# A change to a kernel

A Trainium2 kernel in Tile. Each change is traced through the code before it is run; then its result is given, and at the end why.

## The inputs

From the reference program:

~~~python
D_MODEL = 1024
BATCH = 1
SEQ = 1024
DEPTH = 1
SSM_GROUP = 16
SSM_WIDTH = D_MODEL // 2
SSM_GROUPS = SSM_WIDTH // SSM_GROUP
SSM_STATE = 64
CONV_WIDTH = D_MODEL
CONV_K = 3
D_FF = 4 * D_MODEL
NORM_EPS = 1e-6
DT_MIN = 1e-3
DT_MAX = 1e-1
SPLIT_SIZES = (SSM_WIDTH, CONV_WIDTH, CONV_WIDTH, CONV_WIDTH, D_MODEL, D_MODEL)
IN_COLS = sum(SPLIT_SIZES)
SPLIT_POINTS = tuple(int(v) for v in np.cumsum(SPLIT_SIZES)[:-1])
kernel_name = "hybrid_s5_shortconv_gated_block"
~~~

The reference program's inputs, by name, type and shape:

~~~text
x: float32 [1, 1024, 1024]
norm_mix_g: float32 [1, 1024]
w_in: float32 [1, 1024, 5632]
b_in: float32 [1, 5632]
lam_re: float32 [1, 32, 64]
lam_im: float32 [1, 32, 64]
log_dt: float32 [1, 32]
ssm_b_re: float32 [1, 32, 64, 16]
ssm_b_im: float32 [1, 32, 64, 16]
ssm_c_re: float32 [1, 32, 16, 64]
ssm_c_im: float32 [1, 32, 16, 64]
ssm_d: float32 [1, 512]
w_glu_a: float32 [1, 512, 1024]
w_glu_b: float32 [1, 512, 1024]
conv_w: float32 [1, 3, 1024]
conv_b: float32 [1, 1024]
w_conv_out: float32 [1, 1024, 1024]
w_out: float32 [1, 1024, 1024]
norm_mlp_g: float32 [1, 1024]
w_ff1: float32 [1, 1024, 4096]
w_ff2: float32 [1, 4096, 1024]
norm_final_g: float32 [1024]
~~~

## The kernel

This version passes the check below. Parts that the changes do not touch are left out, as marked.

~~~python
import math
from contextlib import ExitStack
import concourse.bass as bass
import concourse.tile as tile
from concourse import mybir
from concourse._compat import with_exitstack
from concourse.masks import make_identity
F32 = mybir.dt.float32
F32R = mybir.dt.float32r
I32 = mybir.dt.int32
AF = mybir.ActivationFunctionType
ALU = mybir.AluOpType
P = 128
D = 1024
S = 1024
HALF = 512
EPS = 1e-6
MAGIC = 12582912.0
NQ = 16
CH = 4
NC = S // CH
DFF = 4096
LAST = 256
PREPARE = 20.0
N_WARM = 9
BESIDE = {"u": 0.4, "val": 0.62, "cg": 0.25, "bg": 0.38, "co": 0.28, "gs": 0.5, "gc": 0.5, "glu": 0.3}
C_LRE, C_LIM, C_LDT, C_DSK, C_BIN, C_G1, C_G2, C_GF, C_CW, C_CB = 0, 16, 32, 48, 64, 108, 116, 124, 132, 156
N_PAR = 164
@with_exitstack
def block_kernel(ctx, tc, x_t, par, ssm, w_u, win, wco, wglu, wo, w1, w2, out):
    nc = tc.nc
    V, A, G, T = nc.vector, nc.scalar, nc.gpsimd, nc.tensor
    cpool = ctx.enter_context(tc.tile_pool(name="cpool", bufs=1))
    wpool = ctx.enter_context(tc.tile_pool(name="wpool", bufs=2))
    tpool = ctx.enter_context(tc.tile_pool(name="tpool", bufs=6))
    apool = ctx.enter_context(tc.tile_pool(name="apool", bufs=34))
    psum = ctx.enter_context(tc.tile_pool(name="psum", bufs=8, space=bass.MemoryType.PSUM))
    def unit(name, dt=F32):
        return apool.tile([P, S], dt, tag="u", name=name)
    def half(name, dt=F32):
        return tpool.tile([P, HALF], dt, tag="t", name=name)
    def bank(name):
        return psum.tile([P, HALF], F32, tag="b", name=name)
    HS = [slice(0, HALF), slice(HALF, S)]
    pt = cpool.tile([P, N_PAR], F32, name="pt")
    ident = cpool.tile([P, P], F32, name="ident")
    ones32 = cpool.tile([P, P], F32, name="ones32")
    mhalf = cpool.tile([P, P], F32R, name="mhalf")
    def col(c):
        return pt[:, c:c + 1]
    stream = []
    raws, parts = {}, {}
    def w_load(n):
        if n < len(stream) and n not in raws:
            r = wpool.tile([P, 8, P], F32, tag="wr", bufs=2, name=f"wr{n}")
            nc.sync.dma_start(r, stream[n])
            raws[n] = r
    def w_split(n):
        if n < len(stream):
            r = raws.pop(n)
            hi = wpool.tile([P, 8, P], F32R, tag="wh", name=f"wh{n}")
            lo = wpool.tile([P, 8, P], F32R, tag="wl", name=f"wl{n}")
            A.activation(hi, r, AF.Copy)
            V.tensor_sub(lo, r, hi.bitcast(F32))
            parts[n] = (hi, lo)
    beside = []
    clock = {"pe": 0.0, "credit": 0.0, "job": None}
    def start(gen):
        beside.append([gen, 0.0])
    def draw():
        moved = True
        while moved and clock["credit"] > 0:
            moved = False
            for item in list(beside):
                if item[1] > clock["pe"] or clock["credit"] <= 0:
                    continue
                moved = True
                took = next(item[0], None)
                if took is None:
                    beside.remove(item)
                elif took < 0:
                    item[1] = clock["pe"] - took
                else:
                    clock["credit"] -= took
        clock["credit"] = min(clock["credit"], 1.0)
    def drain():
        while beside:
            clock["pe"] += 1.0
            clock["credit"] = 1.0
            draw()
    def last_split(n):
        w_load(n)
        r = raws.pop(n)
        hi = unit(f"lwh{n}", F32R).rearrange("p (k m) -> p k m", k=8)
        lo = unit(f"lwl{n}", F32R).rearrange("p (k m) -> p k m", k=8)
        A.activation(hi, r, AF.Copy)
        V.tensor_sub(lo, r, hi.bitcast(F32))
        parts[n] = (hi, lo)
    def products(ps, w, idx, xs, cols, start=True, stop=True):
        wh, wl = w
        n = len(idx)
        for i, (j, (xh, xl)) in enumerate(zip(idx, xs)):
            T.matmul(ps, wh[:, j, :], xh[:, cols], start=start and i == 0, stop=False)
            T.matmul(ps, wh[:, j, :], xl[:, cols], start=False, stop=False)
            T.matmul(ps, wl[:, j, :], xh[:, cols], start=False, stop=stop and i == n - 1)
            t = 3 * 0.216 * (cols.stop - cols.start) / HALF
            clock["pe"] += t
            clock["credit"] += BESIDE.get(clock["job"], 0.0) * t
            if i % 4 == 3 or i == n - 1:
                draw()
    conv_out_after = {2: 0, 4: 1, 6: 2}
    order = [("u", 3)]
    for i in range(8):
        order.append(("val", i))
        if i in conv_out_after:
            r = conv_out_after[i]
            order += [("co", r, 0), ("co", r, 1)]
        order += [("cg", i), ("bg", i)]
    order += [("gs", 0), ("co", 3, 0), ("co", 3, 1)]
    order += [("gc", i) for i in range(8)]
    order += [("gs", i) for i in range(1, 8)]
    order += [("glu", i) for i in range(8)]
    order += [("wo", i) for i in range(8)]
    n_slab = DFF // (4 * P)
    order += [("f1", i) for i in range(5)]
    for s in range(n_slab - 1):
        order += [("f2", s, g) for g in range(4)]
        order += [("f1", f) for f in range(4 * s + 5, min(4 * s + 9, 4 * n_slab))]
    base = {"u": 0, "bg": 4, "cg": 12, "val": 20, "gs": 28, "gc": 36}
    for job in order:
        k = job[0]
        if k in base:
            stream.append(win[base[k] + job[1]])
        elif k == "co":
            stream.append(wco[2 * job[1] + job[2]])
        elif k == "glu":
            stream.append(wglu[job[1]])
        elif k == "wo":
            stream.append(wo[job[1]])
        elif k == "f1":
            stream.append(w1[job[1]])
        else:
            stream.append(w2[4 * job[1] + job[2]])
    n_main = len(stream)
    stream += [w2[4 * (n_slab - 1) + g] for g in range(4)]
    V.memset(ones32, 1.0)
    V.tensor_scalar(mhalf, ones32, -0.5, None, op0=ALU.mult)
    warm = unit("warm", F32R)[:, :HALF]
    V.tensor_scalar(warm, ones32[:, 0:1].to_broadcast([P, HALF]), 0.0, None, op0=ALU.mult)
    make_identity(nc, ident)
    w0 = {}
    xr = []
    for k in range(8):
        if k in (0, 1) or k % 2 == 0:
            n = 1 if k < 2 else 2
            w = []
            for nm, dt in (("r", F32), ("h", F32R), ("l", F32R)):
                w.append(unit(f"w0{nm}{k}", dt)[:, :3 * P * n])
            for i in range(n):
                w0[k + i] = (w, i * 3 * P)
            nc.sync.dma_start(w[0].rearrange("p (k m) -> p k m", k=n), w_u[:, k:k + n, :])
        t = unit(f"xr{k}")
        if k == 0:
            nc.sync.dma_start(pt, par)
            for h in range(2):
                nc.sync.dma_start(t[:, HS[h]], x_t[0:P, HS[h]])
        else:
            nc.sync.dma_start(t, x_t[k * P:(k + 1) * P, :])
        xr.append(t)
    for n in range(2):
        w_load(n)
    cvs = ctx.enter_context(ExitStack())
    spool = cvs.enter_context(tc.tile_pool(name="spool", bufs=1))
    swork = cvs.enter_context(tc.tile_pool(name="swork", bufs=12))
    xg = []
    sq = unit("sq")
    def add_square(k):
        if k == 0:
            A.activation(sq, xr[k], AF.Square)
        else:
            A.activation(xr[k], xr[k], AF.Square)
            V.tensor_add(sq, sq, xr[k])
    for k in range(8):
        xh, xl = unit(f"xh{k}", F32R), unit(f"xl{k}", F32R)
        (wr, wh, wl), o = w0[k]
# ... lines 186 to 197 left out
    U = [None] * 4
    ut = [None] * 4
    def evac_u(b, ps):
        ut[b] = unit(f"ut{b}")
        for h in range(2):
            V.tensor_mul(ut[b][:, HS[h]], ps[h], rstd[:, HS[h]])
    def cut_u():
        for b in range(4):
            u = unit(f"U{b}").rearrange("p (q c) -> p q c", q=4)
            tv = ut[b].rearrange("p (c j) -> p j c", j=CH)
            for q in range(4):
                for j in range(CH):
                    o, i = u[32 * j:32 * j + 32, q, :], tv[32 * q:32 * q + 32, j, :]
                    bias = pt[32 * q:32 * q + 32, C_BIN + b:C_BIN + b + 1]
                    if (q + j) % 2:
                        A.activation(o, i, AF.Identity, bias=bias)
                    else:
                        V.tensor_scalar(o, i, bias, None, op0=ALU.add)
                yield 0.6
            U[b] = u
    names = {}
    scratch = {"used": 0}
    def sp(name, w=NQ):
        if name not in names:
            if name in ("th", "tl", "mags"):
                names[name] = spool.tile([P, w], F32, name=f"sp_{name}")
            else:
                o = scratch["used"]
                scratch["used"] = o + w
                names[name] = scratch["t"][:, o:o + w]
        return names[name]
    bc_raw = spool.tile([P, 4, NQ, 16], F32, name="bc_raw")
    bbr = spool.tile([P, NQ, 16], F32, name="bbr")
    bbi = spool.tile([P, NQ, 16], F32, name="bbi")
    asc_r = spool.tile([P, NQ, 5], F32, name="asc_r")
    asc_i = spool.tile([P, NQ, 5], F32, name="asc_i")
    dsc_r = spool.tile([P, NQ, 4], F32, name="dsc_r")
    dsc_i = spool.tile([P, NQ, 4], F32, name="dsc_i")
    iota = spool.tile([P, NC], F32, name="iota")
    Bk = spool.tile([P, 2, 2, P], F32, name="Bk")
    Vk2 = [spool.tile([P, 2, 2, 160], F32, name=f"Vk{i}") for i in range(2)]
    Mk2 = [spool.tile([P, 2, P], F32, name=f"Mk{i}") for i in range(2)]
    WT = spool.tile([P, 2, 2, P], F32, name="WT")
    def rint(dst, src):
        V.tensor_scalar(dst, src, MAGIC, MAGIC, op0=ALU.add, op1=ALU.subtract)
    class E:
        tensor_scalar = G.tensor_scalar
        tensor_copy = G.tensor_copy
        def scalar_tensor_tensor(out, a, scalar, b, op0, op1):
            t = sp("product", 2 * NQ)[:, :out.shape[1]]
            G.tensor_scalar(t, a, scalar, None, op0=op0)
            G.tensor_tensor(out, t, b, op=op1)
        def tensor_mul(out, a, b):
            G.tensor_tensor(out, a, b, op=ALU.mult)
        def tensor_add(out, a, b):
            G.tensor_tensor(out, a, b, op=ALU.add)
        def tensor_sub(out, a, b):
            G.tensor_tensor(out, a, b, op=ALU.subtract)
        def rint(out, a):
            G.tensor_scalar(out, a, MAGIC, MAGIC, op0=ALU.add, op1=ALU.subtract)
    def exp_into(dst, src, w, nm):
        x, k, r, p, k1 = (sp(f"e{nm}{i}", w) for i in range(5))
        i1, i2 = (sp(f"e{nm}{i}", w).bitcast(I32) for i in (5, 6))
# ... lines 261 to 278 left out
        ii = unit("iota_i").bitcast(I32)[:, :NC]
        G.iota(ii, pattern=[[1, NC]], base=0, channel_multiplier=0)
# ... lines 281 to 284 left out
        den, t3 = sp("den"), sp("t3")
# ... lines 286 to 298 left out
        t1, t2 = sp("t1"), sp("t2")
# ... lines 300 to 332 left out
        E.tensor_scalar(t1, k, 0.25, None, op0=ALU.mult)
        E.rint(t1, t1)
        E.scalar_tensor_tensor(m, t1, -4.0, k, op0=ALU.mult, op1=ALU.add)
        E.tensor_scalar(t1, m, 0.0, 2.0, op0=ALU.max, op1=ALU.mult)
# ... lines 337 to 392 left out
        E.tensor_scalar(t2, rh, c2l, None, op0=ALU.mult)
        E.scalar_tensor_tensor(t2, rl, 2.0 / math.pi, t2, op0=ALU.mult, op1=ALU.add)
        E.tensor_scalar(t1, rh, c2h, None, op0=ALU.mult)
# ... lines 396 to 401 left out
    def sh(name):
        return swork.tile([P, HALF], F32, tag="sh", name=name)
    def u_of(qq):
        return U[qq // 4][:, qq % 4, :]
    def ssm_step(s):
        q = slice(2 * s, 2 * s + 2)
        Vk, Mk = Vk2[s % 2], Mk2[s % 2]
        if s == 0:
            yield -PREPARE
        def outer(n, ar_, ai_, xr_, xi_, dst, first):
            w = 2 * n * 16
            ba = lambda z: z[:, q, :].unsqueeze(3).to_broadcast([P, 2, n, 16])
# ... lines 414 to 441 left out
        V.tensor_scalar(f, a1, 0.25, None, op0=ALU.add)
# ... lines 443 to 447 left out
        A.activation(sn, a1, AF.Sin, scale=two_pi)
        A.activation(cs, f, AF.Sin, scale=two_pi)
# ... lines 450 to 465 left out
        pr, pi = bank(f"psxr{s}"), bank(f"psxi{s}")
# ... lines 467 to 487 left out
        yr, t2 = sh(f"yr{s}"), sh(f"t2{s}")
# ... lines 489 to 497 left out
        py = bank(f"psy{s}")
# ... lines 499 to 524 left out
    ssm_params()
    def inv_rms(ps, sums, nm):
        w = sums[0].shape[-1]
        n = w // P
        for j in range(n):
            for i, t in enumerate(sums):
                T.matmul(
                    ps[:, j:j + 1], t[:, j * P:(j + 1) * P], ones32[:, 0:1], start=i == 0, stop=i == len(sums) - 1
                )
        t = half(f"{nm}v")
        v, y, z = (t[:, 8 * i:8 * i + n] for i in range(3))
        V.tensor_scalar(v, ps[:, :n], 1.0 / D, EPS, op0=ALU.mult, op1=ALU.add)
        A.activation(z, v, AF.Sqrt)
        V.reciprocal(y, z)
        V.tensor_mul(z, y, y)
        V.tensor_mul(z, z, v)
        V.scalar_tensor_tensor(y, z, 3.0, y, op0=ALU.subtract, op1=ALU.mult)
        if n <= 2:
            d = half(f"{nm}d")[:, :w]
            V.scalar_tensor_tensor(
                d.rearrange("p (j t) -> p j t", j=n), ident.unsqueeze(1).to_broadcast([P, n, P]), -0.5,
                y.unsqueeze(2).to_broadcast([P, n, P]), op0=ALU.mult, op1=ALU.mult,
            )
            yield
            T.matmul(ps, ones32, d, start=True, stop=True)
            yield
            return
        hi = t[:, 32:32 + n].bitcast(F32R)
        V.tensor_copy(hi, y)
        V.tensor_sub(z, y, hi.bitcast(F32))
        ds = []
        for i, src in enumerate((hi.bitcast(F32), z)):
            d = half(f"{nm}d{i}", F32R)[:, :w]
            V.tensor_mul(
                d.rearrange("p (j t) -> p j t", j=n),
                ident.unsqueeze(1).to_broadcast([P, n, P]),
                src.unsqueeze(2).to_broadcast([P, n, P]),
            )
            ds.append(d)
        yield
        for i, d in enumerate(ds):
            T.matmul(ps, mhalf, d, start=i == 0, stop=i == 1)
        yield
# ... lines 568 to 572 left out
    for k in range(8):
        xh, xl = xg[k]
        (wr, wh, wl), o = w0[k]
# ... lines 576 to 583 left out
        for h in range(2):
            for e in range(3):
                wc = slice(o + e * P, o + (e + 1) * P)
                c = HS[h]
                T.matmul(ps0[e][h], wh[:, wc], xh[:, c], start=k == 0, stop=False)
                T.matmul(ps0[e][h], wh[:, wc], xl[:, c], start=False, stop=False)
                T.matmul(ps0[e][h], wl[:, wc], xh[:, c], start=False, stop=k == 7)
    w_split(0)
    w_load(2)
    for e in range(3):
        evac_u(e, ps0[e])
    zz = [None] * 4
    def ssm_z():
        for b in range(4):
            zt = late.tile([P, S], F32, tag="l", name=f"zt{b}")
            zv = zt.rearrange("p (c j) -> p j c", j=CH)
            for q in range(4):
                for j in range(CH):
                    o, i = zv[32 * q:32 * q + 32, j, :], U[b][32 * j:32 * j + 32, q, :]
                    if (q + j) % 2:
                        A.activation(o, i, AF.Copy, scale=0.5)
                    else:
                        V.tensor_scalar(o, i, 0.5, None, op0=ALU.mult)
                yield 0.4
            zh = late.tile([P, S], F32R, tag="l", name=f"zh{b}")
            zl = late.tile([P, S], F32R, tag="l", name=f"zl{b}")
            yield -2.0
            A.activation(zh, zt, AF.Copy)
            yield -2.0
            V.tensor_sub(zl, zt, zh.bitcast(F32))
            zz[b] = (zh, zl)
            yield 1.1
    vg = [None] * 8
    Y = [None] * 8
    gs = [None] * 8
    merged = [None] * 8
    hg = [None] * 8
    h = [None] * 8
    h2 = {}
    cur = {}
    late = None
    ssum = None
    def in_proj(n):
        ps = [bank(f"ps{n}_{i}") for i in range(2)]
        for i in range(2):
            products(ps[i], parts[n], range(8), xg, HS[i])
        return ps
    xres = {}
    def load_xres(i):
        xres[i] = late.tile([P, S], F32, tag="l", name=f"xres{i}")
        nc.sync.dma_start(xres[i], x_t[i * P:(i + 1) * P, :])
    for n in range(n_main):
        job = order[n]
        k, i = job[0], job[1]
        clock["job"] = k
        if (k, i) == ("glu", 7):
            load_xres(0)
        elif k == "wo" and i < 7:
            load_xres(i + 1)
        w_load(n + 2)
        w_split(n + 1)
        w_load(n + 3)
        w = parts.get(n)
        if k == "gs" and i == 1:
            drain()
            cvs.close()
            late = ctx.enter_context(tc.tile_pool(name="late", bufs=10))
            start(ssm_z())
        if k == "glu" and i == 0:
            drain()
        if k in base:
            ps = in_proj(n)
        elif k == "co":
            ps = []
            for ii in range(4):
                for hh in range(2):
                    p = bank(f"pc{n}_{ii}_{hh}")
                    products(p, w, [2 * ii, 2 * ii + 1], vg[2 * i:2 * i + 2], HS[hh])
                    o = 4 * job[2] + ii
                    if i == 0:
                        if hh == 0:
                            Y[o] = unit(f"Y{o}")
                        A.activation(Y[o][:, HS[hh]], p, AF.Copy)
                    else:
                        V.tensor_add(Y[o][:, HS[hh]], p, Y[o][:, HS[hh]])
        elif k == "glu":
            ps = []
            for hh in range(2):
                for ab in (1, 0):
                    p = bank(f"pg{n}_{ab}_{hh}")
                    products(p, w, range(4 * ab, 4 * ab + 4), zz, HS[hh])
                    ps.append(p)
        elif k in ("wo", "f1"):
            src = merged if k == "wo" else hg
            ps = [bank(f"pw{n}_{hh}") for hh in range(2)]
            for hh in range(2):
                products(ps[hh], w, range(8), src, HS[hh])
                if n == n_main - 1 and hh == 0:
                    last_split(n_main + 1)
                if k == "f1" and i == 0 and hh == 0:
                    pr = [bank(f"pr2{h}") for h in range(2)]
                    steps = [inv_rms(pr[h], [ssum[:, HS[h]]], f"n{h}") for h in range(2)]
                    for g in steps:
                        next(g)
        elif k == "f2":
            g = job[2]
            for ii in range(2):
                e = 2 * g + ii
                for hh in range(2):
                    p = bank(f"pf{n}_{ii}_{hh}")
                    products(p, w, range(4 * ii, 4 * ii + 4), [h2[4 * i + c] for c in range(4)], HS[hh])
                    V.tensor_add(h[e][:, HS[hh]], p, h[e][:, HS[hh]])
        if k == "u":
            evac_u(i, ps)
            start(cut_u())
            start(ssm_step(0))
        elif k == "val":
            cur["v"] = []
            for hh in range(2):
                t, t2 = half(f"v1_{n}_{hh}"), half(f"v2_{n}_{hh}")
                V.tensor_mul(t, ps[hh], rstd[:, HS[hh]])
                A.activation(t2, t, AF.Identity, bias=col(C_BIN + base[k] + i))
                cur["v"].append(t2)
        elif k == "cg":
            vp = spool.tile([P, S + 2], F32, tag="vp", name=f"vp{i}")
            V.memset(vp[:, 0:2], 0.0)
            for hh in range(2):
                t = half(f"c1_{n}_{hh}")
                V.tensor_mul(t, ps[hh], rstd[:, HS[hh]])
                V.scalar_tensor_tensor(
                    vp[:, 2 + hh * HALF:2 + (hh + 1) * HALF], t, col(C_BIN + base[k] + i), cur["v"][hh],
                    op0=ALU.add, op1=ALU.mult,
                )
            cur["o"] = []
            for hh in range(2):
                o = half(f"cv{i}_{hh}")
                c0 = hh * HALF
                A.activation(
                    o, vp[:, c0:c0 + HALF], AF.Identity, scale=col(C_CW + i), bias=col(C_CB + i)
                )
                for tap in (1, 2):
                    V.scalar_tensor_tensor(
                        o, vp[:, c0 + tap:c0 + tap + HALF], col(C_CW + 8 * tap + i), o,
                        op0=ALU.mult, op1=ALU.add,
                    )
                cur["o"].append(o)
        elif k == "bg":
            vh, vl = unit(f"vh{i}", F32R), unit(f"vl{i}", F32R)
            for hh in range(2):
                t = half(f"b1_{n}_{hh}")
                t2 = half(f"b2_{n}_{hh}")
                V.tensor_mul(t, ps[hh], rstd[:, HS[hh]])
                V.scalar_tensor_tensor(
                    t2, t, col(C_BIN + base[k] + i), cur["o"][hh], op0=ALU.add, op1=ALU.mult
                )
                A.activation(vh[:, HS[hh]], t2, AF.Copy)
                V.tensor_sub(vl[:, HS[hh]], t2, vh[:, HS[hh]].bitcast(F32))
            vg[i] = (vh, vl)
        elif k in ("gs", "gc"):
            if k == "gs":
                gs[i] = unit(f"gs{i}")
            for hh in range(2):
                t = half(f"g1_{n}_{hh}")
                V.tensor_mul(t, ps[hh], rstd[:, HS[hh]])
                b = col(C_BIN + base[k] + i)
                if k == "gs":
                    A.activation(gs[i][:, HS[hh]], t, AF.Sigmoid, bias=b)
                else:
                    t2 = half(f"g2_{n}_{hh}")
                    A.activation(t2, t, AF.Sigmoid, bias=b)
                    V.tensor_mul(Y[i][:, HS[hh]], Y[i][:, HS[hh]], t2)
        elif k == "glu":
            mh, ml = unit(f"mh{i}", F32R), unit(f"ml{i}", F32R)
            for hh in range(2):
                pb, pa = ps[2 * hh], ps[2 * hh + 1]
                t, t2 = half(f"s1_{n}_{hh}"), half(f"s2_{n}_{hh}")
                A.activation(t, pb, AF.Sigmoid)
                V.tensor_mul(t2, pa, t)
                V.tensor_mul(t2, t2, gs[i][:, HS[hh]])
                V.tensor_add(t2, t2, Y[i][:, HS[hh]])
                A.activation(mh[:, HS[hh]], t2, AF.Copy)
                V.tensor_sub(ml[:, HS[hh]], t2, mh[:, HS[hh]].bitcast(F32))
            merged[i] = (mh, ml)
        elif k == "wo":
            h[i] = late.tile([P, S], F32, tag="l", name=f"h{i}")
            hh_, hl_ = unit(f"hh{i}", F32R), unit(f"hl{i}", F32R)
            for hh in range(2):
                c = HS[hh]
                V.tensor_add(h[i][:, c], ps[hh], xres[i][:, c])
                A.activation(hh_[:, c], h[i][:, c], AF.Copy, scale=col(C_G2 + i))
                V.scalar_tensor_tensor(
                    hl_[:, c], h[i][:, c], col(C_G2 + i), hh_[:, c].bitcast(F32),
                    op0=ALU.mult, op1=ALU.subtract,
                )
                if i == 0:
                    if hh == 0:
                        ssum = unit("ssum")
                    A.activation(ssum[:, c], h[i][:, c], AF.Square)
                else:
                    t = half(f"sq_{n}_{hh}")
                    A.activation(t, h[i][:, c], AF.Square)
                    V.tensor_add(ssum[:, c], ssum[:, c], t)
            hg[i] = (hh_, hl_)
        elif k == "f1":
            if i == 0:
                r2 = unit("r2")
                for hh in range(2):
                    next(steps[hh])
                    A.activation(r2[:, HS[hh]], pr[hh], AF.Copy)
            fh, fl = unit(f"fh{i}", F32R), unit(f"fl{i}", F32R)
            for hh in range(2):
                t, t2 = half(f"f1_{n}_{hh}"), half(f"f2_{n}_{hh}")
                V.scalar_tensor_tensor(t, ps[hh], 0.0, r2[:, HS[hh]], op0=ALU.max, op1=ALU.mult)
                V.tensor_mul(t2, t, t)
                A.activation(fh[:, HS[hh]], t2, AF.Copy)
                V.tensor_sub(fl[:, HS[hh]], t2, fh[:, HS[hh]].bitcast(F32))
            h2[i] = (fh, fl)
            if n == n_main - 1:
                last_split(n_main + 2)
                last_split(n_main + 3)
    last = n_slab - 1
    fw = [parts[n_main + g] for g in range(4)]
    xs = [h2[4 * last + c] for c in range(4)]
    def finish(c0, sums, hf):
        p = bank(f"pz{c0}")[:, :LAST]
        g = inv_rms(p, sums, f"z{c0}")
        yield
        next(g)
        yield
        yield
        next(g)
        for i in range(4):
            t = hf[i // 2][:, 2 * (i % 2):2 * (i % 2) + 2, :]
            V.tensor_mul(t, t, p.unsqueeze(1).to_broadcast([P, 2, LAST]))
            o = out[i * 2 * P:(i + 1) * 2 * P, c0:c0 + LAST]
            nc.sync.dma_start(o.rearrange("(e p) t -> p e t", p=P), t)
            if i % 2:
                yield
    pend = None
    for c0 in range(0, S, LAST):
        c = slice(c0, c0 + LAST)
        sums = unit(f"sums{c0}")[:, :LAST]
        hf = [unit(f"hf{c0}_{i}").rearrange("p (e t) -> p e t", e=4) for i in range(2)]
        squares = []
        for e in range(8):
            p = bank(f"pl{c0}_{e}")[:, :LAST]
            products(p, fw[e // 2], range(4 * (e % 2), 4 * (e % 2) + 4), xs, c)
            t = hf[e // 4][:, e % 4, :]
            V.tensor_add(t, p, h[e][:, c])
            sq_e = half(f"zs{c0}_{e}")[:, :LAST] if e else sums
            A.activation(sq_e, t, AF.Square)
            squares.append(sq_e)
            if e < 6:
                A.activation(t, t, AF.Copy, scale=col(C_GF + e))
            if e > 1:
                V.tensor_add(sums, sums, squares[e - 1])
            if pend:
                next(pend, None)
        for e in (6, 7):
            t = hf[1][:, e - 4, :]
            A.activation(t, t, AF.Copy, scale=col(C_GF + e))
        pend = finish(c0, [sums, squares[7]], hf)
    for _ in pend:
        pass
def _layout(x, norm_mix_g, w_in, b_in, lam_re, lam_im, log_dt, ssm_b_re, ssm_b_im, ssm_c_re, ssm_c_im,
            ssm_d, w_glu_a, w_glu_b, conv_w, conv_b, w_conv_out, w_out, norm_mlp_g, w_ff1, w_ff2,
            norm_final_g):
    import numpy as np
    c = np.ascontiguousarray
    x0 = x[0]
    def state(a):
        return a.reshape(NQ, 2, 64).transpose(1, 2, 0).reshape(P, NQ)
    def chan(a):
        return a.reshape(-1, P).T
    dt = np.broadcast_to(log_dt[0].reshape(NQ, 2).T[:, None, :], (2, 64, NQ)).reshape(P, NQ)
    dsk = np.broadcast_to(ssm_d[0].reshape(NQ, 32).T[None], (CH, 32, NQ)).reshape(P, NQ)
    par = np.concatenate(
        [state(lam_re[0]), state(lam_im[0]), dt, dsk, chan(b_in[0]), chan(norm_mix_g[0]), chan(norm_mlp_g[0]),
         chan(norm_final_g)] + [chan(conv_w[0, t]) for t in range(3)] + [chan(conv_b[0])], axis=1)
    b4 = [a[0].reshape(NQ, 2, 64, 16).transpose(1, 2, 0, 3).reshape(P, 256) for a in (ssm_b_re, ssm_b_im)]
    c4 = [a[0].reshape(NQ, 2, 16, 64).transpose(1, 3, 0, 2).reshape(P, 256) for a in (ssm_c_re, ssm_c_im)]
    def blocks(w):
        return c(w.reshape(w.shape[0] // P, P, w.shape[1] // P, P).transpose(2, 1, 0, 3))
    win = blocks(w_in[0])
    co = w_conv_out[0].reshape(4, 2, P, 2, 4, P).transpose(0, 3, 2, 4, 1, 5).reshape(8, P, 8, P)
    gl = np.stack([w_glu_a[0], w_glu_b[0]]).reshape(2, 4, P, 8, P).transpose(3, 2, 0, 1, 4).reshape(8, P, 8, P)
    f2 = w_ff2[0].reshape(8, 4, P, 4, 2, P).transpose(0, 3, 2, 4, 1, 5).reshape(32, P, 8, P)
    return {
        "x_t": c(x0.T), "par": c(par), "ssm": c(np.concatenate(b4 + c4, axis=1)),
        "w_u": c(win[:3].transpose(1, 2, 0, 3).reshape(P, 8, 3 * P)), "win": win, "wco": c(co), "wglu": c(gl),
        "wo": blocks(w_out[0]), "w1": blocks(w_ff1[0]), "w2": c(f2),
    }
def kernel(**inputs):
    import numpy as np
    import concourse.bacc as bacc
    from concourse.bass_utils import run_bass_kernel_spmd
    arrays = _layout(**{k: np.asarray(v) for k, v in inputs.items()})
    nc = bacc.Bacc("TRN2", target_bir_lowering=False, num_devices=1, dynamic_dma_scratch_size=1024)
    aps = {
        k: nc.dram_tensor(f"in_{k}", a.shape, mybir.dt.from_np(a.dtype), kind="ExternalInput").ap()
        for k, a in arrays.items()
    }
    out = nc.dram_tensor("out_t", (D, S), F32, kind="ExternalOutput").ap()
    with tile.TileContext(nc) as tc, tc.manual_schedule():
        block_kernel(tc, *aps.values(), out)
    r = run_bass_kernel_spmd(nc, [{f"in_{k}": a for k, a in arrays.items()}], core_ids=[0])
    return np.ascontiguousarray(r.results[0]["out_t"].T).reshape(1, S, D)
~~~

## The check

Each version is built for the chip and then run in the instruction-level simulator with its race detector on. The run must end, and the outputs must be finite and agree with the reference within bounds. A version can fail by a data race, a semaphore race, a deadlock, NaN or inf, wrong values, a read of memory that it has not written, or a refusal by the build. The simulator fills memory that was never written with NaN and refuses most reads of bytes that still belong to an earlier tile. Tile gives a tile its slot at its first write; tiles of one tag take their slots in the order in which the code first writes them, while other ready work may be reordered; a deadlock over slots is found when the kernel is built.

## Change 1, to the kernel above

~~~diff
--- before.py
+++ after.py
@@ -20,6 +20,8 @@
 CH = 4
 NC = S // CH
 DFF = 4096
+N_PLAIN = 4
+N_GROUP = (32 - N_PLAIN) // 2
 LAST = 256
 PREPARE = 20.0
 N_WARM = 9
@@ -27,14 +29,15 @@
 C_LRE, C_LIM, C_LDT, C_DSK, C_BIN, C_G1, C_G2, C_GF, C_CW, C_CB = 0, 16, 32, 48, 64, 108, 116, 124, 132, 156
 N_PAR = 164
 @with_exitstack
-def block_kernel(ctx, tc, x_t, par, ssm, w_u, win, wco, wglu, wo, w1, w2, out):
+def block_kernel(ctx, tc, x_t, par, ssm, w_u, win, wco, wglu, wo, w1, w1g, w2, out):
     nc = tc.nc
     V, A, G, T = nc.vector, nc.scalar, nc.gpsimd, nc.tensor
     cpool = ctx.enter_context(tc.tile_pool(name="cpool", bufs=1))
-    wpool = ctx.enter_context(tc.tile_pool(name="wpool", bufs=2))
-    tpool = ctx.enter_context(tc.tile_pool(name="tpool", bufs=6))
+    wpool = ctx.enter_context(tc.tile_pool(name="wpool", bufs=6))
+    tpool = ctx.enter_context(tc.tile_pool(name="tpool", bufs=8))
     apool = ctx.enter_context(tc.tile_pool(name="apool", bufs=34))
-    psum = ctx.enter_context(tc.tile_pool(name="psum", bufs=8, space=bass.MemoryType.PSUM))
+    psum_ctx = ctx.enter_context(ExitStack())
+    psum = psum_ctx.enter_context(tc.tile_pool(name="psum", bufs=8, space=bass.MemoryType.PSUM))
     def unit(name, dt=F32):
         return apool.tile([P, S], dt, tag="u", name=name)
     def half(name, dt=F32):
@@ -52,14 +55,14 @@
     raws, parts = {}, {}
     def w_load(n):
         if n < len(stream) and n not in raws:
-            r = wpool.tile([P, 8, P], F32, tag="wr", bufs=2, name=f"wr{n}")
+            r = wpool.tile([P, 8, P], F32, tag="w", name=f"wr{n}")
             nc.sync.dma_start(r, stream[n])
             raws[n] = r
     def w_split(n):
         if n < len(stream):
             r = raws.pop(n)
-            hi = wpool.tile([P, 8, P], F32R, tag="wh", name=f"wh{n}")
-            lo = wpool.tile([P, 8, P], F32R, tag="wl", name=f"wl{n}")
+            hi = wpool.tile([P, 8, P], F32R, tag="w", name=f"wh{n}")
+            lo = wpool.tile([P, 8, P], F32R, tag="w", name=f"wl{n}")
             A.activation(hi, r, AF.Copy)
             V.tensor_sub(lo, r, hi.bitcast(F32))
             parts[n] = (hi, lo)
@@ -88,14 +91,6 @@
             clock["pe"] += 1.0
             clock["credit"] = 1.0
             draw()
-    def last_split(n):
-        w_load(n)
-        r = raws.pop(n)
-        hi = unit(f"lwh{n}", F32R).rearrange("p (k m) -> p k m", k=8)
-        lo = unit(f"lwl{n}", F32R).rearrange("p (k m) -> p k m", k=8)
-        A.activation(hi, r, AF.Copy)
-        V.tensor_sub(lo, r, hi.bitcast(F32))
-        parts[n] = (hi, lo)
     def products(ps, w, idx, xs, cols, start=True, stop=True):
         wh, wl = w
         n = len(idx)
@@ -120,12 +115,6 @@
     order += [("gc", i) for i in range(8)]
     order += [("gs", i) for i in range(1, 8)]
     order += [("glu", i) for i in range(8)]
-    order += [("wo", i) for i in range(8)]
-    n_slab = DFF // (4 * P)
-    order += [("f1", i) for i in range(5)]
-    for s in range(n_slab - 1):
-        order += [("f2", s, g) for g in range(4)]
-        order += [("f1", f) for f in range(4 * s + 5, min(4 * s + 9, 4 * n_slab))]
     base = {"u": 0, "bg": 4, "cg": 12, "val": 20, "gs": 28, "gc": 36}
     for job in order:
         k = job[0]
@@ -133,16 +122,9 @@
             stream.append(win[base[k] + job[1]])
         elif k == "co":
             stream.append(wco[2 * job[1] + job[2]])
-        elif k == "glu":
+        else:
             stream.append(wglu[job[1]])
-        elif k == "wo":
-            stream.append(wo[job[1]])
-        elif k == "f1":
-            stream.append(w1[job[1]])
-        else:
-            stream.append(w2[4 * job[1] + job[2]])
     n_main = len(stream)
-    stream += [w2[4 * (n_slab - 1) + g] for g in range(4)]
     V.memset(ones32, 1.0)
     V.tensor_scalar(mhalf, ones32, -0.5, None, op0=ALU.mult)
     warm = unit("warm", F32R)[:, :HALF]
@@ -617,37 +599,51 @@
     Y = [None] * 8
     gs = [None] * 8
     merged = [None] * 8
-    hg = [None] * 8
-    h = [None] * 8
-    h2 = {}
     cur = {}
     late = None
-    ssum = None
+    h = [None] * 8
+    wo_w = []
+    dram = ctx.enter_context(tc.tile_pool(name="dram", bufs=1, space=bass.MemoryType.DRAM))
+    hd = [dram.tile([P, S], F32, tag=f"hd{i}", name=f"hd{i}") for i in range(8)]
+    h2d = [dram.tile([P, S], F32, tag=f"h2d{i}", name=f"h2d{i}") for i in range(DFF // P)]
+    def load_x(i):
+        h[i] = late.tile([P, S], F32, tag="l", name=f"h{i}")
+        nc.sync.dma_start(h[i], x_t[i * P:(i + 1) * P, :])
+    def wtile(nm):
+        return wpool.tile([P, 8, P], F32R, tag="w", name=nm)
+    def raw_load(src, nm):
+        r = wpool.tile([P, 8, P], F32, tag="w", name=f"r{nm}")
+        nc.sync.dma_start(r, src)
+        return r
+    def cut(r, nm, mk):
+        hi, lo = mk(f"h{nm}"), mk(f"l{nm}")
+        A.activation(hi, r, AF.Copy)
+        V.tensor_sub(lo, r, hi.bitcast(F32))
+        return hi, lo
+    def wo_cut(i):
+        mk = lambda nm: unit(nm, F32R).rearrange("p (k m) -> p k m", k=8)
+        wo_w.append(cut(raw_load(wo[i], f"wo{i}"), f"wo{i}", mk))
     def in_proj(n):
         ps = [bank(f"ps{n}_{i}") for i in range(2)]
         for i in range(2):
             products(ps[i], parts[n], range(8), xg, HS[i])
         return ps
-    xres = {}
-    def load_xres(i):
-        xres[i] = late.tile([P, S], F32, tag="l", name=f"xres{i}")
-        nc.sync.dma_start(xres[i], x_t[i * P:(i + 1) * P, :])
     for n in range(n_main):
         job = order[n]
         k, i = job[0], job[1]
         clock["job"] = k
-        if (k, i) == ("glu", 7):
-            load_xres(0)
-        elif k == "wo" and i < 7:
-            load_xres(i + 1)
         w_load(n + 2)
         w_split(n + 1)
         w_load(n + 3)
         w = parts.get(n)
+        if n == n_main - 1:
+            wo_cut(0)
+            for e in range(4):
+                load_x(e)
         if k == "gs" and i == 1:
             drain()
             cvs.close()
-            late = ctx.enter_context(tc.tile_pool(name="late", bufs=10))
+            late = ctx.enter_context(tc.tile_pool(name="late", bufs=11))
             start(ssm_z())
         if k == "glu" and i == 0:
             drain()
@@ -673,26 +669,6 @@
                     p = bank(f"pg{n}_{ab}_{hh}")
                     products(p, w, range(4 * ab, 4 * ab + 4), zz, HS[hh])
                     ps.append(p)
-        elif k in ("wo", "f1"):
-            src = merged if k == "wo" else hg
-            ps = [bank(f"pw{n}_{hh}") for hh in range(2)]
-            for hh in range(2):
-                products(ps[hh], w, range(8), src, HS[hh])
-                if n == n_main - 1 and hh == 0:
-                    last_split(n_main + 1)
-                if k == "f1" and i == 0 and hh == 0:
-                    pr = [bank(f"pr2{h}") for h in range(2)]
-                    steps = [inv_rms(pr[h], [ssum[:, HS[h]]], f"n{h}") for h in range(2)]
-                    for g in steps:
-                        next(g)
-        elif k == "f2":
-            g = job[2]
-            for ii in range(2):
-                e = 2 * g + ii
-                for hh in range(2):
-                    p = bank(f"pf{n}_{ii}_{hh}")
-                    products(p, w, range(4 * ii, 4 * ii + 4), [h2[4 * i + c] for c in range(4)], HS[hh])
-                    V.tensor_add(h[e][:, HS[hh]], p, h[e][:, HS[hh]])
         if k == "u":
             evac_u(i, ps)
             start(cut_u())
@@ -764,46 +740,284 @@
                 A.activation(mh[:, HS[hh]], t2, AF.Copy)
                 V.tensor_sub(ml[:, HS[hh]], t2, mh[:, HS[hh]].bitcast(F32))
             merged[i] = (mh, ml)
-        elif k == "wo":
-            h[i] = late.tile([P, S], F32, tag="l", name=f"h{i}")
-            hh_, hl_ = unit(f"hh{i}", F32R), unit(f"hl{i}", F32R)
-            for hh in range(2):
-                c = HS[hh]
-                V.tensor_add(h[i][:, c], ps[hh], xres[i][:, c])
-                A.activation(hh_[:, c], h[i][:, c], AF.Copy, scale=col(C_G2 + i))
-                V.scalar_tensor_tensor(
-                    hl_[:, c], h[i][:, c], col(C_G2 + i), hh_[:, c].bitcast(F32),
-                    op0=ALU.mult, op1=ALU.subtract,
-                )
-                if i == 0:
-                    if hh == 0:
-                        ssum = unit("ssum")
-                    A.activation(ssum[:, c], h[i][:, c], AF.Square)
-                else:
-                    t = half(f"sq_{n}_{hh}")
-                    A.activation(t, h[i][:, c], AF.Square)
-                    V.tensor_add(ssum[:, c], ssum[:, c], t)
-            hg[i] = (hh_, hl_)
-        elif k == "f1":
+        if n == n_main - 1:
+            for e in range(4, 8):
+                load_x(e)
+    ssum = unit("ssum")
+    r2 = unit("r2")
+    def wo_half(hh, after):
+        c = HS[hh]
+        for i in range(8):
+            if hh == 0 and i < 7:
+                wo_cut(i + 1)
+            p = bank(f"pw{hh}_{i}")
+            products(p, wo_w[i], range(8), merged, c)
+            V.tensor_add(h[i][:, c], p, h[i][:, c])
+            nc.gpsimd.dma_start(hd[i][:, c], h[i][:, c])
             if i == 0:
-                r2 = unit("r2")
+                A.activation(ssum[:, c], h[i][:, c], AF.Square)
+            else:
+                t = half(f"sq{hh}_{i}")
+                A.activation(t, h[i][:, c], AF.Square)
+                V.tensor_add(ssum[:, c], ssum[:, c], t)
+            after(i)
+    def rms_steps(hh):
+        c = HS[hh]
+        p = bank(f"pr2{hh}")
+        g = inv_rms(p, [ssum[:, c]], f"n{hh}")
+        next(g)
+        yield
+        next(g)
+        A.activation(r2[:, c], p, AF.Copy)
+        yield
+    xop = {}
+    def put(name, kb, src):
+        if (name, kb // 2) not in xop:
+            xop[name, kb // 2] = [unit(f"x{q}{name}{kb // 2}", F32R) for q in "hl"]
+        o = slice((kb % 2) * HALF, (kb % 2 + 1) * HALF)
+        hi, lo = (t[:, o] for t in xop[name, kb // 2])
+        A.activation(hi, src, AF.Copy)
+        V.tensor_sub(lo, src, hi.bitcast(F32))
+    def operand(name, kb):
+        o = slice((kb % 2) * HALF, (kb % 2 + 1) * HALF)
+        return [t[:, o] for t in xop[name, kb // 2]]
+    def normed(k, hh):
+        c = HS[hh]
+        V.scalar_tensor_tensor(h[k][:, c], h[k][:, c], col(C_G2 + k), r2[:, c], op0=ALU.mult, op1=ALU.mult)
+        put(f"B{1 + k // 4}{1 + hh}", k % 4, h[k][:, c])
+    steps = [None, None]
+    def during_second(i):
+        if i == 0:
+            steps[0] = rms_steps(0)
+            next(steps[0])
+        elif i == 1:
+            next(steps[0])
+        elif i < 6:
+            for k in ((0, 1), (4, 5), (2, 3), (6, 7))[i - 2]:
+                normed(k, 0)
+        if i >= 5:
+            if i == 5:
+                plain_cut(0)
+            plain_cut(i - 4)
+    plain_w = []
+    def plain_cut(i):
+        if i < N_PLAIN and len(plain_w) == i:
+            mk = wtile if i < 2 else lambda nm: unit(nm, F32R).rearrange("p (k m) -> p k m", k=8)
+            plain_w.append(cut(raw_load(w1[i], f"p{i}"), f"p{i}", mk))
+    def square_out(b, hh, r):
+        f = half(f"f{b}_{hh}")
+        V.tensor_mul(f, r, r)
+        nc.gpsimd.dma_start(h2d[b][:, HS[hh]], f)
+    def plain(b, hh):
+        p = bank(f"pp{b}_{hh}")
+        wh, wl = plain_w[b]
+        for k in range(8):
+            xh, xl = operand(f"B{1 + k // 4}{1 + hh}", k % 4)
+            T.matmul(p, wh[:, k, :], xh, start=k == 0, stop=False)
+            T.matmul(p, wh[:, k, :], xl, start=False, stop=False)
+            T.matmul(p, wl[:, k, :], xh, start=False, stop=k == 7)
+        r = half(f"r{b}_{hh}")
+        A.activation(r, p, AF.Relu)
+        square_out(b, hh, r)
+    wo_half(0, lambda i: None)
+    wo_half(1, during_second)
+    for b in range(N_PLAIN):
+        plain(b, 0)
+        if b == 0:
+            plain_cut(3)
+            steps[1] = rms_steps(1)
+            next(steps[1])
+        elif b == 1:
+            next(steps[1])
+            for k in (0, 1, 4, 5):
+                normed(k, 1)
+        elif b == 2:
+            for k in (2, 3, 6, 7):
+                normed(k, 1)
+    psum_ctx.close()
+    psum2 = ctx.enter_context(tc.tile_pool(name="psum2", bufs=6, space=bass.MemoryType.PSUM))
+    pseed = ctx.enter_context(tc.tile_pool(name="pseed", bufs=1, space=bass.MemoryType.PSUM))
+    psum = psum2
+    seeds = [pseed.tile([P, HALF], F32, tag=f"s{i}", name=f"seed{i}") for i in range(2)]
+    def ltile(nm, dt):
+        return late.tile([P, S], dt, tag="l", name=nm).rearrange("p (a k m) -> p a k m", a=2, k=4)
+    def utile(nm, dt):
+        return unit(nm, dt).rearrange("p (a k m) -> p a k m", a=2, k=4)
+    gw = {}
+    def group_load(g):
+        if g < N_GROUP:
+            rs = []
+            for j in range(2):
+                r = wpool.tile([P, 8, P], F32, tag="w", name=f"g{g}_{j}")
+                nc.sync.dma_start(r, w1g[g, j])
+                rs.append(r.rearrange("p (a k) m -> p a k m", a=2))
+            gw[g] = {"raw": rs}
+    def group_steps(g):
+        if g >= N_GROUP:
+            return
+        (r0, r1), w = gw[g]["raw"], gw[g]
+        def hi_of(nm, mk, src, n=2):
+            hi = mk(f"gh{nm}{g}", F32R)
+            A.activation(hi[:, :n], src, AF.Copy)
+            return hi
+        def lo_of(nm, mk, src, hi, n=2):
+            lo = mk(f"gl{nm}{g}", F32R)
+            V.tensor_sub(lo[:, :n], src, hi[:, :n].bitcast(F32))
+            return lo
+        t1 = utile(f"gs1_{g}", F32)
+        V.tensor_add(t1[:, 0], r1[:, 0], r1[:, 1])
+        V.tensor_add(t1[:, 1], t1[:, 0], r0[:, 0])
+        h0 = hi_of("0", ltile, r0)
+        yield
+        h1 = hi_of("1", utile, t1)
+        l0 = lo_of("0", ltile, r0, h0)
+        w["P1"], w["P2"] = ((h0[:, i], l0[:, i]) for i in range(2))
+        yield
+        t2 = ltile(f"gs2_{g}", F32)
+        V.tensor_add(t2[:, 0], t1[:, 1], r0[:, 1])
+        V.tensor_add(t2[:, 1], r0[:, 0], r1[:, 0])
+        l1 = lo_of("1", utile, t1, h1)
+        w["P5"], w["P6"] = ((h1[:, i], l1[:, i]) for i in range(2))
+        yield
+        h2_ = hi_of("2", ltile, t2)
+        yield
+        l2 = lo_of("2", ltile, t2, h2_)
+        w["P3"], w["P7"] = ((h2_[:, i], l2[:, i]) for i in range(2))
+        h3 = hi_of("3", ltile, r1[:, 1:], 1)
+        yield
+        l3 = lo_of("3", ltile, r1[:, 1:], h3, 1)
+        w["P4"] = (h3[:, 0], l3[:, 0])
+    X_OF = {"P1": "B11", "P2": "B21", "P3": "B22", "P4": "t4", "P5": "t1", "P6": "n2", "P7": "t3"}
+    def chain(p, g, name, first):
+        wh, wl = gw[g][name]
+        for kb in range(4):
+            xh, xl = operand(X_OF[name], kb)
+            T.matmul(p, wh[:, kb, :], xh, start=first and kb == 0, stop=False, skip_group_check=True)
+            T.matmul(p, wh[:, kb, :], xl, start=False, stop=False, skip_group_check=True)
+            T.matmul(p, wl[:, kb, :], xh, start=False, stop=kb == 3, skip_group_check=True)
+    for b in (2, 3, 0, 1):
+        plain(b, 1)
+        if b == 2:
+            group_load(0)
+            for kb in range(4):
+                t = half(f"t1_{kb}")
+                V.tensor_sub(t, h[kb][:, HS[0]], h[kb][:, HS[1]])
+                put("t1", kb, t)
+        elif b == 3:
+            prep = group_steps(0)
+            next(prep)
+            next(prep)
+        if b in (3, 0, 1):
+            for kb in {3: (0,), 0: (1, 2), 1: (3,)}[b]:
+                b11, b12 = (h[kb][:, HS[i]] for i in range(2))
+                b21, b22 = (h[kb + 4][:, HS[i]] for i in range(2))
+                V.tensor_sub(b12, b12, b22)
+                V.tensor_sub(b11, b11, b12)
+                put("n2", kb, b11)
+                put("t3", kb, b12)
+                V.tensor_sub(b21, b21, b11)
+                put("t4", kb, b21)
+    for _ in prep:
+        pass
+    group_load(1)
+    for s in seeds:
+        T.matmul(s, mhalf, operand("B11", 0)[0], start=True, stop=True)
+    def finish_c21(g):
+        r = half(f"r21_{g}")
+        A.activation(r, seeds[g % 2], AF.Relu)
+        square_out(N_PLAIN + 2 * g + 1, 0, r)
+    def relu_square_out(b, hh, t):
+        V.scalar_tensor_tensor(t, t, 0.0, t, op0=ALU.max, op1=ALU.mult)
+        nc.gpsimd.dma_start(h2d[b][:, HS[hh]], t)
+    n_slab = DFF // (4 * P)
+    slab = {}
+    raw2 = {}
+    w2p = {}
+    def slab_load(s):
+        for c in range(4):
+            t = unit(f"hr{s}_{c}")
+            nc.sync.dma_start(t, h2d[4 * s + c])
+            raw2[s, c] = t
+    def slab_cut(s, c):
+        t = raw2.pop((s, c))
+        hi, lo = unit(f"fh{s}_{c}", F32R), unit(f"fl{s}_{c}", F32R)
+        A.activation(hi, t, AF.Copy)
+        V.tensor_sub(lo, t, hi.bitcast(F32))
+        slab.setdefault(s, []).append((hi, lo))
+    def w2_cut(n, mk):
+        w2p[n] = cut(raw_load(w2[n], f"w2_{n}"), f"w2_{n}", mk)
+    for g in range(N_GROUP):
+        last_g = g == N_GROUP - 1
+        b0 = N_PLAIN + 2 * g
+        group_load(g + 2)
+        prep = group_steps(g + 1)
+        seed = seeds[g % 2]
+        pa, pe = bank(f"pa{g}"), bank(f"pe{g}")
+        chain(pa, g, "P1", True)
+        A.activation(seed, pa, AF.Copy, scale=-1.0)
+        next(prep, None)
+        if g:
+            chain(seeds[(g - 1) % 2], g - 1, "P4", False)
+            finish_c21(g - 1)
+        chain(pe, g, "P5", True)
+        s5 = half(f"s5_{g}")
+        A.activation(s5, pe, AF.Copy)
+        next(prep, None)
+        if last_g:
+            slab_load(0)
+        chain(pa, g, "P2", False)
+        r = half(f"r11_{g}")
+        A.activation(r, pa, AF.Relu)
+        square_out(b0, 0, r)
+        next(prep, None)
+        if last_g:
+            slab_cut(0, 0)
+            slab_cut(0, 1)
+        chain(seed, g, "P6", False)
+        v2 = half(f"v2_{g}")
+        A.activation(v2, seed, AF.Copy)
+        next(prep, None)
+        if last_g:
+            slab_cut(0, 2)
+        chain(pe, g, "P3", False)
+        t = half(f"c12_{g}")
+        V.tensor_sub(t, pe, v2)
+        relu_square_out(b0, 1, t)
+        next(prep, None)
+        if last_g:
+            slab_cut(0, 3)
+            w2_cut(0, wtile)
+        chain(seed, g, "P7", False)
+        t = half(f"c22_{g}")
+        V.tensor_sub(t, seed, s5)
+        relu_square_out(b0 + 1, 1, t)
+        for _ in prep:
+            pass
+    chain(seeds[(N_GROUP - 1) % 2], N_GROUP - 1, "P4", False)
+    finish_c21(N_GROUP - 1)
+    h = []
+    for e in range(8):
+        t = late.tile([P, S], F32, tag="l", name=f"ha{e}")
+        nc.sync.dma_start(t, hd[e])
+        h.append(t)
+    for s in range(n_slab - 1):
+        slab_load(s + 1)
+        for g in range(4):
+            n = 4 * s + g
+            if n + 1 < 4 * (n_slab - 1):
+                w2_cut(n + 1, wtile)
+            if s == n_slab - 2:
+                mk = lambda nm: unit(nm, F32R).rearrange("p (k m) -> p k m", k=8)
+                w2_cut(4 * (n_slab - 1) + g, mk)
+            slab_cut(s + 1, g)
+            for ii in range(2):
+                e = 2 * g + ii
                 for hh in range(2):
-                    next(steps[hh])
-                    A.activation(r2[:, HS[hh]], pr[hh], AF.Copy)
-            fh, fl = unit(f"fh{i}", F32R), unit(f"fl{i}", F32R)
-            for hh in range(2):
-                t, t2 = half(f"f1_{n}_{hh}"), half(f"f2_{n}_{hh}")
-                V.scalar_tensor_tensor(t, ps[hh], 0.0, r2[:, HS[hh]], op0=ALU.max, op1=ALU.mult)
-                V.tensor_mul(t2, t, t)
-                A.activation(fh[:, HS[hh]], t2, AF.Copy)
-                V.tensor_sub(fl[:, HS[hh]], t2, fh[:, HS[hh]].bitcast(F32))
-            h2[i] = (fh, fl)
-            if n == n_main - 1:
-                last_split(n_main + 2)
-                last_split(n_main + 3)
-    last = n_slab - 1
-    fw = [parts[n_main + g] for g in range(4)]
-    xs = [h2[4 * last + c] for c in range(4)]
+                    p = bank(f"pf{n}_{ii}_{hh}")
+                    products(p, w2p[n], range(4 * ii, 4 * ii + 4), slab[s], HS[hh])
+                    V.tensor_add(h[e][:, HS[hh]], p, h[e][:, HS[hh]])
+    fw = [w2p[4 * (n_slab - 1) + g] for g in range(4)]
+    xs = slab[n_slab - 1]
     def finish(c0, sums, hf):
         p = bank(f"pz{c0}")[:, :LAST]
         g = inv_rms(p, sums, f"z{c0}")
@@ -867,11 +1081,13 @@
     win = blocks(w_in[0])
     co = w_conv_out[0].reshape(4, 2, P, 2, 4, P).transpose(0, 3, 2, 4, 1, 5).reshape(8, P, 8, P)
     gl = np.stack([w_glu_a[0], w_glu_b[0]]).reshape(2, 4, P, 8, P).transpose(3, 2, 0, 1, 4).reshape(8, P, 8, P)
+    w1 = blocks(w_ff1[0])
+    g1 = w1[N_PLAIN:].reshape(N_GROUP, 2, P, 2, 4, P).reshape(N_GROUP, 2, P, 8, P)
     f2 = w_ff2[0].reshape(8, 4, P, 4, 2, P).transpose(0, 3, 2, 4, 1, 5).reshape(32, P, 8, P)
     return {
         "x_t": c(x0.T), "par": c(par), "ssm": c(np.concatenate(b4 + c4, axis=1)),
         "w_u": c(win[:3].transpose(1, 2, 0, 3).reshape(P, 8, 3 * P)), "win": win, "wco": c(co), "wglu": c(gl),
-        "wo": blocks(w_out[0]), "w1": blocks(w_ff1[0]), "w2": c(f2),
+        "wo": blocks(w_out[0]), "w1": w1[:N_PLAIN], "w1g": c(g1), "w2": c(f2),
     }
 def kernel(**inputs):
     import numpy as np
~~~

### Trace

1. The diff in order.
- Constants: `N_PLAIN = 4`, `N_GROUP = 14`. New DRAM argument `w1g`.
- `wpool`: tags `wr`, `wh`, `wl` (2 slots each) become one tag `w` with 6 slots. `tpool` goes from 6 to 8 slots. `psum` moves into its own ExitStack.
- `last_split` is removed. `order` and `stream` stop after `glu`.
- New DRAM tiles `hd0..7` and `h2d0..31`; helpers `load_x`, `raw_load`, `cut`, `wo_cut`. `late` goes from 10 to 11 slots of tag `l`.
- The `wo`, `f1` and `f2` branches are removed. New: `wo_half`, `rms_steps`, `put`, `normed`, `plain`.
- PSUM is re-pooled as `psum2` (6 banks) and `pseed` (2 banks). A seven-product scheme runs over 14 groups, followed by a slab loop that reloads from DRAM.
- `_layout` gains `w1g`.

2. Argument order. The dictionary gives x_t, par, ssm, w_u, win, wco, wglu, wo, w1, w1g, w2, and the signature has the same order. `w1[4:]` is (28, 128, 8, 128), reshaped to (14, 2, 128, 8, 128), so `w1g[g, j]` is [128, 8, 128] and matches tile `r`. This closes.

3. Algebra of the seven products. Let A11 and A12 be `r0[:, 0]` and `r0[:, 1]`, and A21 and A22 the same of `r1`.
- Weight side: P5 has A21+A22; P6 has A21+A22+A11; P3 has A21+A22+A11+A12; P7 has A11+A21.
- Data side: t1 = B11-B12; t3 = B12-B22; n2 = B11-B12+B22; t4 = B21-n2.
- C11 = P1+P2 in `pa`.
- `seed` = -P1+P6 = `v2`, and C12 = P5+P3-v2 = P5+P3+P1-P6. The B11 coefficient is S+A11-(S+A11) = 0, with S = A21+A22. The B12 coefficient is -S+(S+A11) = A11. The B22 coefficient is (S+A11+A12)-(S+A11) = A12. This is correct.
- C22 = -P1+P6+P7-P5. B11: -A11+S+A11-S = 0. B12: -(S+A11)+(A11+A21)+S = A21. B22: (S+A11)-(A11+A21) = A22. Correct.
- C21 = -P1+P6+P7+P4. B11: -A11+(S+A11)-A22 = A21. B21: A22. B12: -(S+A11)+(A11+A21)+A22 = 0. B22: (S+A11)-(A11+A21)-A22 = 0. Correct.

4. Does accumulation onto a ScalarE-written seed hold? `T.matmul(s, mhalf, ..., start=True, stop=True)` covers all 512 columns and 128 partitions of each seed bank, so every bit is set. By the Trainium skill's PSUM page, ScalarE writes change no bit, and a matmul without the first flag adds where the bit is set. No later `start=True` goes to a seed bank: `chain(seed, g, "P6", False)`, P7 and P4 all pass False. `pa` and `pe` start on P1 and P5 and continue on P2 and P3. For g = 0, 1 and 13 the seed index is 0, 1 and 1, and P4 of g-1 is read by `finish_c21` before that seed is rewritten at g+1. This closes.

5. PSUM space. Eight banks are closed by `psum_ctx.close()`, then 6 + 2 = 8. `bank` reads the rebound local `psum`. Both `rms_steps` generators have issued their bank reads before the close. This closes.

6. Plain part. `during_second` at i = 5 cuts 0 and 1, at i = 6 cuts 2, and at i = 7 cuts 3; the later `plain_cut(3)` finds length 4 and does nothing. `normed` covers all eight k for half 0 at i = 2..5, and for half 1 at b = 1 and 2, before `plain(b, 1)`. `hd` is written by DMA from `h` before `normed` overwrites it in place, and that write-after-read order is tracked by the tile. This closes.

7. SBUF in the late phase, in bytes per partition. `apool` 34 × 4096 = 139264. `wpool` 6 × 4096 = 24576. `tpool` 8 × 2048 = 16384. `cpool` 656 + 3 × 512 = 2192. `late` 11 × 4096 = 45056. The sum is 227472. The SBUF page gives 224 KiB = 229376 active; with `dynamic_dma_scratch_size=1024` about 228352 is left. It fits, with a few hundred to spare.

8. SBUF in the earlier phase: while `spool` and `swork` are open, `late` is not, but the enlarged `tpool` is. Does that sum fit?
- `swork`: `bufs=12`, tag `sh`, 2048 each: 24576. No hunk touches it; the offset between the hunks at 133 and 617 stays -18.
- `spool`: bc_raw 4096, bbr and bbi 2048, asc_r and asc_i 640, dsc_r and dsc_i 512, iota 1024, Bk 2048, two Vk at 2560 = 5120, two Mk at 1024 = 2048, WT 2048, th/tl/mags at least 192, vp 1026 × 4 = 4104. Sum 23880.
- Could `Vk0` and `Vk1` share a slot? Both are created once and alternate through `Vk2[s % 2]`, so with one slot the second could not be written while the first still has later uses. They are separate, and so are the two Mk.
- Before the change: 139264 + 24576 + 12288 + 2192 + 24576 + 23880 = 226776. That is under 228352 by 1576, consistent with a version that builds.
- After it: `wpool` is unchanged at 24576, `tpool` is 4096 larger, nothing else in this phase shrinks. The total is 230872.
- This exceeds 228352 by 2520, and exceeds even the full 229376 by 1496. Left-out lines in this phase can only add tiles.

9. Can the excess be avoided by lifetime? `tpool` is opened at the top and entered on `ctx`, so it is held through `cvs`. `cvs.close()` comes only at `("gs", 1)`. `vp` belongs to `spool` itself, used by `cg`. All these pools are therefore open together, and the removed blocks (`last_split`, `wo`, `f1`, `f2`) used slots of shared tags, not pools of their own. The suspicion is confirmed.

10. Remaining places. The `w` tag mixes raw and cut tiles over 6 slots: the main loop holds parts n and n+1 (4 tiles) plus raw tiles n+2 and n+3, which is 6. At the steady point `w_split(n+1)` needs slots freed by parts n-1, whose products are already issued, so no cycle shows. `h2d` reads in `slab_load` follow tracked DRAM tile writes; slab 0 covers blocks 0..3, all plain, written before the groups.

11. Weighing. Algebra, seed bits, banks and the late-phase space hold on the printed lines. The one fault is space in the phase with `spool` and `swork` open, where `tpool` at 8 slots brings the reservation to 230872 bytes per partition. It does not depend on schedule and is met at allocation, before any simulation. The forecast is that the build refuses the kernel for lack of SBUF space.

Verdict before the run: the build refuses it (chance of passing: 8 in 100).

### Result

The version was refused by the build.

~~~text
ValueError: Not enough space for pool "swork" with 24 kb per partition, max_allocated=0 in MemoryType.SB. There was 21.28125 kb per partition left
  Pool allocated at kernel.py:156
  line 1104, in kernel: block_kernel(tc, *aps.values(), out)
~~~

## Trying a fix

Step 8 found it: `tpool` raised to `bufs=8` holds 4096 bytes more while `spool` and `swork` are open. The message gives `swork` needing 24576 bytes and 21792 left, 2784 short, against the traced 2520. A repair must free 2784; one 2048-byte slot is too little, two suffice.

~~~diff
--- before.py
+++ after.py
@@ -35,5 +35,5 @@
     cpool = ctx.enter_context(tc.tile_pool(name="cpool", bufs=1))
     wpool = ctx.enter_context(tc.tile_pool(name="wpool", bufs=6))
-    tpool = ctx.enter_context(tc.tile_pool(name="tpool", bufs=8))
+    tpool = ctx.enter_context(tc.tile_pool(name="tpool", bufs=6))
     apool = ctx.enter_context(tc.tile_pool(name="apool", bufs=34))
     psum_ctx = ctx.enter_context(ExitStack())
~~~

With 4096 bytes back, 25888 are left for the 24576 of `swork`, and `late` gains room too. The new risk is slots of `t`: `inv_rms` holds three tiles across its yields and `plain` adds two, so five are live; the groups need fewer. Six should do. Faults hidden until now weigh more: `apool` reaches exactly 34 while `n2`, `t3` and `t4` are built, `h3` must wait for a `zz` slot, and the GpSimd DMAs have only a small scratch. Chance of passing: 77 in 100.

The patched version passed the check.

The run confirms that `tpool` at 6 lets the pools fit and that no second fault stops the kernel; it was not run on a chip. The patch cures the shortage. It gives up two `t` slots and the overlap they could allow in the groups; a separate pool opened after `cvs.close()` could supply them. The forecast's "`inv_rms` holds three tiles across its yields" is false: `v`, `y`, `z` and `hi`, all slices of one tile, are last read before the first yield, so only the two `d` tiles stay, and four are live with `plain`.

## Why change 1 failed

Pools that are open at once must fit together in the partition. The rule comes from the build's message and from the code, where `tpool` is entered on `ctx` and stays open for the whole kernel. The earlier kernel was protected by its six `t` slots, which left `swork` a small spare. The merged `w` tag costs nothing, since its six slots equal the former 2 + 2 + 2.

On a chip. The build refuses this version, so no program exists and nothing reaches a chip.

The trace in hindsight. Step 8 decided it, with step 9 showing that the pools overlap in time. Its margins come from printed tiles only. "This exceeds 228352 by 2520" is too low by 264 bytes against the message, and "under 228352 by 1576" is too high by the same 264: the earlier kernel's real spare was 25888 - 24576 = 1312. The difference may lie in left-out lines, in rounding or in the assumed limit of 228352, which the printed code and the message do not separate. Step 7's total of 227472 recounts, but the patched version reserves only 223376 there, so its run does not test that fit. The message supports it: 21792 left plus at least 23880 for `spool` is more than the 45056 of `late`. The passing run also bears out the seven products, the seed accumulation and the bank count, whose lines the patch leaves alone.

To carry over. When a change enlarges a pool that stays open across several phases, by more `bufs` or by more or larger tiles, add up every phase in which other pools are open beside it, not only the phase that wanted the slots. Where that sum does not fit, slots needed only late can go in a pool opened after the early ones close.
